# A change to a kernel

A Trainium2 kernel in raw Bass. Each change is traced through the code before it is run; then its result is given, and at the end why.

## The inputs

From the reference program:

~~~python
D_MODEL = 1024
BATCH = 1
SEQ = 256
DEPTH = 1
N_META = 16
BLOCK = 128
D_FF = 2816
EPS = 1e-6
NEG_INF = -1e30
MLA_HEADS = 8
MLA_Q_RANK = 256
MLA_KV_RANK = 128
MLA_NOPE_DIM = 64
MLA_ROPE_DIM = 32
MLA_QK_DIM = MLA_NOPE_DIM + MLA_ROPE_DIM
MLA_V_DIM = 64
ROPE_THETA = 10000.0
FOX_HEADS = 8
FOX_HEAD_DIM = 64
D_MIX = MLA_HEADS * MLA_V_DIM + FOX_HEADS * FOX_HEAD_DIM
IN_SPLITS = (MLA_Q_RANK, MLA_KV_RANK, MLA_ROPE_DIM, 3 * FOX_HEADS * FOX_HEAD_DIM, FOX_HEADS)
D_IN = sum(IN_SPLITS)
HG_HEADS = 8
HG_DK = 128
HG_DV = D_MODEL // HG_HEADS
HG_KW = HG_HEADS * HG_DK
HG_VW = HG_HEADS * HG_DV
HG_CHUNK = 32
CONV_WIDTH = D_MODEL
CONV_K = 31
IN_SIZES = (HG_KW, HG_KW, HG_VW, HG_VW, CONV_WIDTH, CONV_WIDTH, D_MODEL, D_MODEL)
IN_SPLITS_2 = tuple(int(s) for s in np.cumsum(IN_SIZES)[:-1])
N_IN = sum(IN_SIZES)
PEER_HEADS = 8
PEER_NKEYS = 128
PEER_EXPERTS = PEER_NKEYS * PEER_NKEYS
PEER_DQ = 256
PEER_TOPK = 16
PEER_BLOCK = 128
_drawn_inputs = setup_inputs
def setup_inputs(seed=0):
    out = dict(first_inputs(seed))
    for name, value in second_inputs(seed + 1).items():
        if name != "x":
            out[name + "_2"] = value
    return out
def setup_inputs(seed=0):
    import zlib
    import numpy as np
    out = dict(_drawn_inputs(seed))
    spreads = {}
    factors = {'g_ffn1': 5.328,
     'g_mix': 5.182,
     'g_cq': 8.0,
     'g_ckv': 8.0,
     'g_q_mla': 8.0,
     'g_k_mla': 8.0,
     'g_q_fox': 8.0,
     'g_k_fox': 8.0,
     'g_ffn2': 6.301,
     'ada_b_2': 3.912,
     'norm1_g_2': 8.0,
     'hg_norm_g_2': 45.881,
     'conv_b_2': 64.0,
     'conv_ln_g_2': 64.0,
     'conv_ln_b_2': 64.0,
     'norm2_g_2': 59.456,
     'final_g_2': 7.932}
    for name, (base, spread) in spreads.items():
        noise = np.random.default_rng([zlib.crc32(name.encode()), seed]).standard_normal(out[name].shape)
        drawn = base * np.exp(spread * noise) if base else spread * noise
        out[name] = jnp.asarray(drawn.astype(out[name].dtype))
    for name, factor in factors.items():
        out[name] = (out[name] * factor).astype(out[name].dtype)
    return out
~~~

## The kernel

This version passes the check below. Parts that the changes do not touch are left out, as marked.

~~~python
from contextlib import ExitStack
import numpy as np
import concourse.bass as bass
from concourse import mybir
F32 = mybir.dt.float32
F32R = mybir.dt.float32r
U32 = mybir.dt.uint32
ACT = mybir.ActivationFunctionType
ALU = mybir.AluOpType
AX_X = mybir.AxisListType.X
P = 128
D = 1024
KT = D // P
SEQ = 256
N_META = 16
T = N_META + SEQ
X0 = N_META
TT = SEQ // P
D_FF = 2816
FT = D_FF // P
EPS = 1e-6
HEADS = 8
QK = 96
NOPE = 64
ROPE = 32
HD = 64
PE_ROW = 64
FL_ROW = 96
CONV_K = 31
PAD = CONV_K - 1
TOPK = 16
NKEYS = 128
RING = 4
BLOCKS = 16
PIECE = BLOCKS * P
HALF = PIECE // 2
ADA_Q = 4
ADA_W = 6 * D // ADA_Q
WIDE = 64
ARENA_SLOTS = 11
SLOTS = ARENA_SLOTS + 2
HEAD_ROWS = TT * TOPK
ROWS = HEADS * HEAD_ROWS
GROUP = 4
SINGLE = ROWS - 3 * GROUP
GROUPS = [slice(n, n + GROUP) for n in range(0, SINGLE, GROUP)] + [slice(n, n + 1) for n in range(SINGLE, ROWS)]
RING_HEADS = [4, 5]
HALF_HEADS = {1: (4, 0), 3: (4, 1), 5: (5, 0), 7: (5, 1), 9: (6, 0), 11: (6, 1), 13: (7, 0), 15: (7, 1)}
FIRST_HEADS = 4
HEAD_SLOTS = [3, 4, 0, 8]
SLOT_ORDER = [1, 2, 5, 6, 7, 9, 10] + HEAD_SLOTS
GAIN_AFTER = 16
FINAL_STEPS = 5
HALF_D = D // 2
RESIDUAL_FROM = 44
DIAGS = 8
N_BLOCKS = NKEYS * NKEYS // P
W_IN_BLOCKS = 7
ADA_BLOCKS = 1
BEFORE_ADA = 24
FOX_SCALE = HD ** -0.5
MLA_SCALE = QK ** -0.5
NEG = -1e30
FFN_P = FT + FT * KT // BLOCKS
PARTS = [("ffn1", FFN_P), ("w_in", 8), ("w_out", 4), ("ffn2", FFN_P), ("z", 16), ("zi", 4), ("z_gate", 12),
         ("w_b", 4), ("w_a", 4), ("w_out_2", 4), ("wq", 8)]
BASE = {}
_at = 0
for _name, _n in PARTS:
    BASE[_name] = _at
    _at += _n
N_PIECES = _at
VECS = [("g_ffn1", 8), ("g_mix", 8), ("g_ffn2", 8), ("norm1", 8), ("lb0", 8), ("lb1", 8), ("hg_g", 8),
        ("conv_b", 8), ("ln_g", 8), ("ln_b", 8), ("norm2", 8), ("c", 8), ("ada_b", 48), ("g_cq", 2),
        ("g_ckv", 1), ("g_q", 1), ("g_k", 1), ("g_fq", 1), ("g_fk", 1), ("b_f", 1), ("conv_w", 8 * CONV_K)]
COL = {}
_at = 0
for _name, _n in VECS:
    COL[_name] = _at
    _at += _n
N_COLS = _at
CONSTS = [("ident", P), ("mean_d", P), ("mean_256", P), ("mean_128", P), ("mean_64", P), ("mean_96", P),
          ("ones", P), ("rot", P), ("cos", T), ("sin", T), ("neg_mask", P), ("iota", TOPK), ("sel", HEADS)]
CON = {}
_at = 0
for _name, _n in CONSTS:
    CON[_name] = (_at, _n)
    _at += _n
N_CONSTS = _at
LEVELS = [1, 2, 4, 8, 16, 32, 64, P]
def constants():
    c = np.zeros((P, N_CONSTS), np.float32)
    def put(name, a):
        at = CON[name][0]
        c[:a.shape[0], at:at + a.shape[1]] = a
    put("ident", np.eye(P, dtype=np.float32))
    for name, n in (("mean_d", D), ("mean_256", 256), ("mean_128", 128)):
        put(name, np.full((P, P), 1.0 / n, np.float32))
    put("mean_96", np.full((QK, QK), 1.0 / QK, np.float32))
    put("mean_64", np.kron(np.eye(2), np.full((HD, HD), 1.0 / HD)).astype(np.float32))
    put("ones", np.ones((P, P), np.float32))
    half = ROPE // 2
    rot = np.zeros((QK, QK), np.float32)
    for i in range(half):
        rot[NOPE + half + i, NOPE + i] = -1.0
        rot[NOPE + i, NOPE + half + i] = 1.0
    put("rot", rot)
    freq = (1.0 / (np.float32(10000.0) ** (np.arange(half, dtype=np.float32) / np.float32(half)))).astype(np.float32)
    ang = (np.arange(T, dtype=np.float32)[None, :] * freq[:, None]).astype(np.float32).astype(np.float64)
    cos = np.ones((QK, T), np.float32)
    sin = np.zeros((QK, T), np.float32)
    for at in (NOPE, NOPE + half):
        cos[at:at + half] = np.cos(ang)
        sin[at:at + half] = np.sin(ang)
    put("cos", cos)
    put("sin", sin)
    put("neg_mask", np.where(np.arange(P)[None, :] > np.arange(P)[:, None], NEG, 0.0).astype(np.float32))
    sel = np.zeros((P, HEADS), np.float32)
    for h in range(HEADS):
        sel[FL_ROW + h, h] = 1.0 / FOX_SCALE
    put("sel", sel)
    put("iota", np.broadcast_to(np.arange(TOPK, dtype=np.float32), (P, TOPK)))
    masks = np.zeros((P, len(LEVELS) - 1, 2, HD), np.uint32)
    s = np.arange(P)[:, None]
    for n, b in enumerate(LEVELS[:-1]):
        t = np.arange(P).reshape(-1, 2, b)[:, 1].reshape(1, HD)
        masks[:, n] = (s // b == t // b - 1)[:, None, :]
    return c, masks.reshape(P, -1)
def runs(base, n, peel=0):
    at, out = base, []
    while at < base + n:
        left = base + n - at
        if at % RING == 0 and left >= 2 * RING and at - base >= peel:
            out.append((at, left // RING))
            at += left // RING * RING
        else:
            out.append((at, 0))
            at += 1
    return out
def each_piece(eng, base, n, body, peel=0):
    for at, turns in runs(base, n, peel):
        if not turns:
            body(at, at % RING, at // RING)
            continue
        with eng.Fori(0, turns) as i:
            for slot in range(RING):
                body(i * RING + (at + slot), slot, i + at // RING)
def program(nc, a, out):
    ctx = ExitStack()
    with ctx:
        def sb(name, shape, dt=F32):
            return ctx.enter_context(nc.sbuf_tensor(name, shape, dt))
        def sem(name):
            return ctx.enter_context(nc.semaphore(name))
        pairs = nc.dram_tensor("pairs", (NKEYS * NKEYS, 2 * D), F32, kind="Internal").ap()
        ps = ctx.enter_context(nc.psum_tensor("ps", [P, 8, 512], F32))
        ring = sb("ring", [P, RING, PIECE])
        h = sb("h", [P, KT, T])
        u_all = sb("u", [P, KT * T])
        u = u_all[:, :].rearrange("p (k t) -> p k t", t=T)
        cols = sb("cols", [P, N_COLS])
        con = sb("con", [P, N_CONSTS])
        masks = sb("masks", [P, (len(LEVELS) - 1) * P], U32)
        rstd = sb("rstd", [P, T])
        silu_c = sb("silu_c", [P, KT])
        ada = sb("ada", [P, 48])
        lb = sb("lb", [P, 6, KT])
        gain1 = sb("gain1", [P, KT])
        gain2 = sb("gain2", [P, KT])
        eps = sb("eps", [P, 1])
        warm = sb("warm", [P, 1])[:, :]
        ARENA = 34816
        arena_at = -(-nc.sbuf_base // 32) * 32
        arena = sb("arena", [P, ARENA])
        spot = [0]
        def place(at=None):
            if at is not None:
                spot[0] = at
        def view(*shape):
            n = int(np.prod(shape))
            assert spot[0] + n <= ARENA, (spot[0], n)
            v = arena[:, spot[0]:spot[0] + n]
            spot[0] += n
            names = "abcd"[:len(shape)]
            if len(shape) == 1:
                return v
            return v.rearrange(f"p ({' '.join(names)}) -> p {' '.join(names)}",
                               **dict(zip(names, shape)))
        def parts(name, *shape):
            t = nc.alloc_sbuf_tensor_at(name, [P] + list(shape), F32R, offset=arena_at + 4 * spot[0])
            view(*shape)
            return t[:, :, :], t[:, :, :].bitcast(F32)
        def C(name):
            at, n = CON[name]
            return con[:, at:at + n]
        def V(name, k=0, n=1):
            return cols[:, COL[name] + k:COL[name] + k + n]
# ... lines 198 to 266 left out
        AT = view(HEADS, 3, P)
# ... lines 268 to 377 left out
        kn_done = sem("kn_done")
# ... lines 379 to 385 left out
        rope_step = sem("rope_step")
# ... lines 387 to 461 left out
        PROJ_BANKS = 6
        STAT_BANKS = [0, 0, 0, 0, 3]
        HEAD_BANKS = [3, 4, 5, 7]
        FK_BANKS = [2, 0, 1, 2]
        NORM_BANKS = [0, 1, 2, 6]
        GATES = [ACT.Silu, ACT.Sigmoid, ACT.Sigmoid]
        Z_BANKS = [4, 5, 6, 7]
        GATE_BANKS = [4, 5, 6]
        LN_BANK = 7
        LEVEL_BANKS = [2, 0]
        GAPS = [0]
        GAPS.append(BASE["ffn2"] - BASE["w_out"])
        GAPS.append(GAPS[1] + BASE["w_b"] - BASE["z_gate"])
        def half_number(part, piece, e):
            return (piece - GAPS[part]) * 2 + e
        def w_parts(part):
            return (late_hi, late_lo, late_hi_f) if part == 2 else (w_hi, w_lo, w_hi_f)
        def q_scale(hd, t):
            return qscale[:, t * HEADS + hd:t * HEADS + hd + 1] if hd < HEADS else FOX_SCALE
        NORM_COLS = [slice(0, T), slice(0, T), xc, xc, xc]
        Y_BANKS = [0, 2]
        RING_SLOTS = [(BASE["wq"] + hd - FIRST_HEADS) % RING for hd in RING_HEADS]
        SLOT_AT = SLOT_ORDER * 3 + [ARENA_SLOTS] + SLOT_ORDER + [ARENA_SLOTS + 1]
        while len(SLOT_AT) < ROWS:
            SLOT_AT.append(SLOT_AT[-SLOTS])
        TURN = [SLOT_AT[:n].count(SLOT_AT[n]) for n in range(ROWS)]
        def slot_of(n):
            at = SLOT_AT[n]
            return rows[:, at, :] if at < ARENA_SLOTS else ring[:, RING_SLOTS[at - ARENA_SLOTS], :]
        def landing(n):
            return row_in[SLOT_AT[n]], TURN[n] * 16 + 16
        def held_before(n):
            return max(i for i in range(n) if SLOT_AT[i] == SLOT_AT[n])
        def q_bank(hd):
            return 6 if hd >= FIRST_HEADS else hd % 2 * 2
        def q_pieces(hd):
            return 2 * hd + 2 * TT
        def score_pieces(hd):
            return hd + TT
# ... lines 501 to 551 left out
            def first_head(hd):
                sp.dma_start(rows[:, HEAD_SLOTS[hd], :], a["stream"][BASE["wq"] + hd]).then_inc(first_heads_in, 16)
# ... lines 554 to 617 left out
        def _(act):
            act.dma_start(con[:, :], a["con"]).then_inc(con_in, 16)
            act.dma_start(cols[:, :], a["cols"]).then_inc(cols_in, 16)
            def high(k, piece, slot, turn, e):
# ... lines 622 to 628 left out
            def high2(k, piece, slot, turn):
                for e in range(2):
                    high(k, piece + 2, (slot + 2) % RING, turn + (slot + 2) // RING, e)
# ... lines 632 to 636 left out
            def norm(n, between=()):
                c = NORM_COLS[n]
                w = c.stop - c.start
                if n == 0:
                    act.wait_ge(x_in, 16)
                    act.wait_ge(set_up, 1)
                dst = sq if n < 3 else sq2
                act.activation(warm, eps[:, :], ACT.Sqrt)
                for k in range(KT):
                    if n:
                        act.wait_ge(h_done, KT * (n - 1) + k + 1)
                    act.activation(dst[:, k, 0:w], h[:, k, c], ACT.Square).then_inc(sq_done, 1)
                for part in between:
                    part()
                act.wait_ge(ss_done, n + 1)
                act.activation(rstd[:, 0:w], ps[:, STAT_BANKS[n], 0:w], ACT.Sqrt, bias=eps[:, :]).then_inc(sqrt_done, 1)
            def ffn(k):
                base = BASE["ffn2" if k else "ffn1"]
                w = SEQ if k else T
                def body(piece, slot, turn):
                    act.wait_ge(half_used, half_number(k, piece, 1))
                    act.activation(act_g[:, slot, 0:w], ps[:, 2 * slot, 0:w], ACT.Silu).then_inc(silu_done, 1)
                    high2(k, piece, slot, turn)
                each_piece(act, base, FT, body, peel=0 if k else RING)
                each_piece(act, base + FT, FFN_P - FT - 1, lambda *piece: high2(k, *piece))
# ... lines 662 to 778 left out
            def forget_or_query(piece, slot, turn):
                z_copy((piece - BASE["z"]) * 2, ACT.Copy, piece, slot, turn)
            def gate_copy(i):
                act.wait_ge(z_mm, i + 1)
                act.activation(gates[:, i // KT, i % KT, :], ps[:, GATE_BANKS[i % 3], 0:SEQ], GATES[i // KT]).then_inc(z_ev, 1)
# ... lines 784 to 822 left out
            def late(n):
                piece = BASE["w_b"] + n // 2
                high(2, piece, piece % RING, piece // RING, n % 2)
# ... lines 826 to 860 left out
            def tok_copy(n):
                act.wait_ge(tok_mm, n + 1)
                act.activation(hf[:, n // 2, n % 2 * 512:n % 2 * 512 + 512], ps[:, 6 + n % 2, :], ACT.Copy).then_inc(tok_ev, 1)
            def gate_exp(hd):
                act.wait_ge(gate_sub, hd + 1)
                act.activation(own_gate, own_gate, ACT.Exp).then_inc(gate_e, 1)
# ... lines 867 to 871 left out
            def first_scores(t):
                act.wait_ge(sc_mm, t + 1)
                act.activation(own_scores[:, t].rearrange("p e n -> p (e n)"), ps[:, 4, t * SEQ:(t + 1) * SEQ], ACT.Copy
                               ).then_inc(sc_ev, 1)
            def shifted(k):
                act.wait_ge(u_scaled, KT + k + 1)
                act.activation(u[:, k, 0:SEQ], u[:, k, 0:SEQ], ACT.Identity, bias=ada[:, 24 + k:25 + k]).then_inc(u_done, 1)
# ... lines 879 to 883 left out
            def score_copy(hd):
                act.wait_ge(sc_mm, score_pieces(hd))
                act.activation(scores[:, hd].rearrange("p t e n -> p (t e n)"), ps[:, 4 + hd % 2, :], ACT.Copy
                               ).then_inc(sc_ev, 1)
# ... lines 888 to 902 left out
            def mean_root(t):
                act.wait_ge(fin_step, FINAL_STEPS * t + 3)
                act.activation(fin[:, 2 * t + 1:2 * t + 2], fin[:, 2 * t:2 * t + 1], ACT.Sqrt, bias=eps[:, :],
                               scale=1.0 / D).then_inc(fin_act, 1)
# ... lines 907 to 944 left out
        def _(dve):
            steps = {}
            def then(ins, s):
                steps[s.name] = steps.get(s.name, 0) + 1
                ins.then_inc(s, 1)
                dve.wait_ge(s, steps[s.name])
# ... lines 951 to 953 left out
            then(dve.tensor_tensor(lb[:, 2], V("lb1", 0, KT), lb[:, 0], ALU.subtract), lb_step)
            def norm(n, gain, shift=None, split=True):
                c = NORM_COLS[n]
                w = c.stop - c.start
                def u_low(k):
                    dve.wait_ge(u_hi_done, KT * n + k + 1)
                    dve.tensor_tensor(u_lo[:, k, 0:w], u[:, k, 0:w], u_hi_f[:, k, 0:w], ALU.subtract).then_inc(u_lo_done, 1)
                def shifted(k):
                    dve.wait_ge(u_scaled, KT * (n - 3) + k + 1)
                    dve.tensor_scalar(u[:, k, 0:w], u[:, k, 0:w], shift(k), None, ALU.add).then_inc(u_done, 1)
                dve.wait_ge(sqrt_done, n + 1)
                dve.reciprocal(rstd[:, 0:w], rstd[:, 0:w]).then_inc(rstd_done, 1)
                dve.wait_ge(rstd_done, n + 1)
                for k in range(KT):
                    ins = dve.scalar_tensor_tensor(u[:, k, 0:w], h[:, k, c], gain(k), rstd[:, 0:w], ALU.mult, ALU.mult)
                    if shift is None:
                        ins.then_inc(u_done, 1)
                        if k >= 2:
                            u_low(k - 2)
                    else:
                        ins.then_inc(u_scaled, 1)
                        if k:
                            shifted(k - 1)
                        if split and k >= 3:
                            u_low(k - 3)
                if shift is not None:
                    shifted(KT - 1)
                if split:
                    for k in range(KT - 2 if shift is None else KT - 3, KT):
                        u_low(k)
            def low(k, piece, slot):
                half = slot % 2 * 2
                dve.wait_ge(hi_done, half_number(k, piece, 1))
                dve.tensor_tensor(w_lo[:, half, :], ring[:, slot, 0:HALF], w_hi_f[:, half, :], ALU.subtract).then_inc(lo_done, 1)
            def low2(k, piece, slot):
                low(k, piece + 2, (slot + 2) % RING)
# ... lines 990 to 994 left out
            def ffn(k):
                base = BASE["ffn2" if k else "ffn1"]
                w = SEQ if k else T
                def body(piece, slot):
                    f = piece - (base - FT * k)
                    g = act_g[:, slot, 0:w]
                    dve.wait_ge(silu_done, f + 1)
                    dve.wait_ge(half_used, half_number(k, piece, 2))
                    dve.tensor_tensor(g, g, ps[:, 2 * slot + 1, 0:w], ALU.mult).then_inc(glu_made, 1)
                    dve.wait_ge(glu_made, f + 1)
                    dve.tensor_copy(glu_hi[:, bass.ds(piece - base, 1), 0:w].rearrange("p o t -> p (o t)"), g).then_inc(glu_high, 1)
                    dve.wait_ge(glu_high, f + 1)
                    dve.tensor_tensor(glu_lo[:, bass.ds(piece - base, 1), 0:w].rearrange("p o t -> p (o t)"), g,
                                      glu_hi_f[:, bass.ds(piece - base, 1), 0:w].rearrange("p o t -> p (o t)"), ALU.subtract
                                      ).then_inc(glu_done, 1)
                    low2(k, piece, slot)
                if k:
                    each_piece(dve, base, FT, lambda piece, slot, turn: body(piece, slot))
                    for piece in range(base + FT, base + FFN_P - 1):
                        low2(k, piece, piece % RING)
                else:
                    n = FT // (2 * RING)
                    with dve.Fori(0, n) as i:
                        for j in range(2 * RING):
                            body(i * (2 * RING) + j, j % RING)
                            if j % 2:
                                ada_add(i, j // 2)
                    for piece in range(n * 2 * RING, FFN_P):
                        if piece < FT:
                            body(piece, piece % RING)
                        elif piece < FFN_P - 1:
                            low2(k, piece, piece % RING)
                        if piece % 2 and piece < KT * ADA_Q:
                            ada_add(piece // (2 * RING), piece % (2 * RING) // 2)
                c = slice(0, T) if k == 0 else xc
                for m in range(KT):
                    dve.wait_ge(down_done, KT * k + m + 1)
                    dve.scalar_tensor_tensor(h[:, m, c], ps[:, m, 0:w], 0.5, h[:, m, c], ALU.mult, ALU.add
                                             ).then_inc(h_done, 1)
                low2(k, base + FFN_P - 1, (base + FFN_P - 1) % RING)
# ... lines 1035 to 1099 left out
            for hd in range(HEADS):
                dve.wait_ge(kn_mm, hd + 1)
                dve.wait_ge(rope_step, 3 * (4 + hd) + 3)
                dve.tensor_tensor(km[0:QK, hd, :], km[0:QK, hd, :], ps[0:QK, NORM_BANKS[hd % 4], 0:T], ALU.mult
                                  ).then_inc(kn_done, 1)
            dve.wait_ge(f_ln, 1)
# ... lines 1106 to 1154 left out
            TAPS = 2 * (CONV_K - 1)
            tap = [0]
            def unit_made(pair):
                both = slice(2 * pair, 2 * pair + 2)
                dve.wait_ge(z_ev, 4 * (pair + 1))
                dve.tensor_tensor(pad_glu[:, both, PAD:PAD + SEQ], z[:, 0, both], z[:, 1, both], ALU.mult).then_inc(pad_done, 1)
# ... lines 1161 to 1189 left out
            def blocks(x, b, e):
                v = x.rearrange("p h t -> p (h t)").rearrange("p (n e b) -> p n e b", e=2, b=b)
                return v[:, :, e, :]
            def last(x, b, e):
                v = x.rearrange("p h t -> p (h t)").rearrange("p (n e b) -> p n e b", e=2, b=b)
                return v[:, :, e, b - 1:b].broadcast_to([P, KT * SEQ // (2 * b), b])
# ... lines 1196 to 1277 left out
            def tile_made(name, m):
                dve.wait_ge(half_used, half_number(2, BASE[name], m + 1))
# ... lines 1280 to 1288 left out
            def merged_low(m):
                dve.wait_ge(m_hi_done, m + 1)
                dve.tensor_tensor(m_lo[:, m, :], gates[:, 1, m, :], m_hi_f[:, m, :], ALU.subtract).then_inc(m_lo_done, 1)
# ... lines 1292 to 1324 left out
            def step(ins):
                ins.then_inc(tk, 1)
                count[0] += 1
            def passed():
                dve.wait_ge(tk, count[0])
# ... lines 1330 to 1335 left out
            def without(chains, rests):
                for (v, _, src), rest in zip(chains, rests):
                    step(dve.match_replace(rest, v[:, 0:8], src, -3.0e38))
            def of(tiles):
                return slice(tiles[0], tiles[-1] + 1)
            def square(tiles):
                return [P, len(tiles), TOPK, TOPK]
# ... lines 1343 to 1430 left out
            def squared(t):
                then(dve.tensor_tensor_reduce(hf[:, t, :], acc[:, t, :], acc[:, t, :], 1.0, 0.0, ALU.mult, ALU.add,
                                              fin[:, 2 * t:2 * t + 1]), fin_step)
            def scaled(t):
                dve.wait_ge(fin_act, t + 1)
                if t == 0:
                    dve.wait_ge(final_in, 16)
                then(dve.reciprocal(fin[:, 8 + t:9 + t], fin[:, 2 * t + 1:2 * t + 2]), fin_step)
                then(dve.scalar_tensor_tensor(acc[:, t, :], acc[:, t, :], fin[:, 8 + t:9 + t], final_g, ALU.mult, ALU.mult),
                     fin_step)
            for t in range(TT):
                for part in (choose_halves, choose_rest, choose_sums, choose_index):
                    part(0, [t])
            dve.wait_ge(tok_ev, 4)
            parts = (choose_halves, choose_rest, choose_sums, choose_index)
            for g, group in enumerate(GROUPS):
                hd, at = divmod(g, HEAD_ROWS // GROUP)
                for n in range(group.start, group.stop):
                    dot(n)
                    if n == group.start and g and n <= SINGLE:
                        weights(g - 1)
                    if n >= SINGLE:
                        weights(g)
                    if n == ROWS - 11:
                        gained(0)
                    if n == ROWS - 10:
                        added(0)
                    if n == ROWS - 9:
                        squared(0)
                    if n == ROWS - 6:
                        scaled(0)
                if g == 0:
                    gate_made(0)
                if hd < HEADS - 1:
                    if at < len(parts):
                        parts[at](hd + 1)
                    if at == len(parts):
                        gate_made(hd + 1)
            def last_half(half):
                c = slice(half * HALF_D, (half + 1) * HALF_D)
                if half:
                    dve.wait_ge(row_summed, ROWS)
                else:
                    dve.wait_ge(first_half, 1)
                    dve.wait_ge(tok_mm, 4 * TT)
                then(dve.tensor_tensor(acc[:, 1, c], ps[:, Y_BANKS[1] + half, :], y_gain[:, c], ALU.mult), fin_step)
                then(dve.tensor_tensor(acc[:, 1, c], acc[:, 1, c], ps[:, 6 + half, :], ALU.add), fin_step)
            for half in range(2):
                last_half(half)
            for half in range(2):
                c = slice(half * HALF_D, (half + 1) * HALF_D)
                then(dve.tensor_tensor(hf[:, 1, c], acc[:, 1, c], final_g[:, c], ALU.mult), fin_step)
            dve.wait_ge(fin_act, 2)
            then(dve.reciprocal(fin[:, 9:10], fin[:, 7:8]), fin_step)
            dve.wait_ge(end_act, 3)
            dve.tensor_scalar(acc[:, 1, 0:HALF_D], hf[:, 1, 0:HALF_D], fin[:, 9:10], None, ALU.mult).then_inc(half_out, 1)
        @block.tensor
        def _(pe):
            def parts_ready(k, piece, e):
                if e:
                    pe.wait_ge(used, piece + 1)
                else:
                    pe.wait_ge(lo_done, piece + (1 - GAPS[k]))
            def split_tile(dst, k, piece, slot, e, w, ready=None, x=(u_hi, u_lo)):
                half = slot % 2 * 2 + e
                hi, lo, _ = w_parts(k)
                parts_ready(k, piece, e)
                for b in range(KT):
                    if ready:
                        ready(b)
                    block = slice(b * P, (b + 1) * P)
                    pe.matmul(dst, hi[:, half, block], x[0][:, b, 0:w], start=(b == 0), stop=False)
                    pe.matmul(dst, hi[:, half, block], x[1][:, b, 0:w], start=False, stop=False)
                    mm = pe.matmul(dst, lo[:, half, block], x[0][:, b, 0:w], start=False, stop=(b == KT - 1))
                mm.then_inc(half_used, 1)
            def blk(slot, b):
                return ring[:, slot, b * P:(b + 1) * P]
            LAG = 3
            def square_mean(n, k):
                w = NORM_COLS[n].stop - NORM_COLS[n].start
                src = sq if n < 3 else sq2
                pe.wait_ge(sq_done, KT * n + k + 1)
                mm = pe.matmul(ps[:, STAT_BANKS[n], 0:w], C("mean_d"), src[:, k, 0:w], start=(k == 0), stop=(k == KT - 1))
                if k == KT - 1:
                    mm.then_inc(ss_done, 1)
            def norm(n, first=0):
                for k in range(first, KT):
                    square_mean(n, k)
            def ffn(k):
                base = BASE["ffn2" if k else "ffn1"]
                w = SEQ if k else T
                def up(piece, slot, turn):
                    f = piece - (base - FT * k)
                    if not (k == 0 and isinstance(piece, int) and piece < RING):
                        pe.wait_ge(glu_done, f - (RING - 1))
                    first = isinstance(piece, int) and piece == base
                    if k and isinstance(piece, int) and piece == base + 2:
                        pe.wait_ge(ada_done, 1)
                    for e in range(2):
                        split_tile(ps[:, 2 * slot + e, 0:w], k, piece, slot, e, w,
                                   (lambda b: pe.wait_ge(u_lo_done, KT * 2 * k + b + 1)) if first and e == 0 else None)
                each_piece(pe, base, FT, up, peel=0 if k else RING)
                def sums_by_age():
                    for age in range(RING):
                        pe.wait_ge(glu_done, FT * (k + 1) - (RING - 1) + age)
                        slot = (base + FT - RING + age) % RING
                        yield from (2 * slot, 2 * slot + 1)
                def down(piece, slot, turn):
                    f = (piece - (base + FT)) * 2
                    for e in range(2):
                        half = slot % 2 * 2 + e
                        parts_ready(k, piece, e)
                        first = isinstance(f, int) and f + e == 0
                        hi = glu_hi[:, bass.ds(f + e, 1), 0:w].rearrange("p o t -> p (o t)")
                        lo = glu_lo[:, bass.ds(f + e, 1), 0:w].rearrange("p o t -> p (o t)")
                        for m in sums_by_age() if first else range(KT):
                            block = slice(m * P, (m + 1) * P)
                            pe.matmul(ps[:, m, 0:w], w_hi[:, half, block], hi, start=first, stop=False)
                            pe.matmul(ps[:, m, 0:w], w_hi[:, half, block], lo, start=False, stop=False)
                            mm = pe.matmul(ps[:, m, 0:w], w_lo[:, half, block], hi, start=False, stop=False)
                        mm.then_inc(half_used, 1)
                each_piece(pe, base + FT, FFN_P - FT - 1, down, peel=1)
                last = base + FFN_P - 1
                for e in range(2):
                    parts_ready(k, last, e)
                for m in range(KT):
                    block = slice(m * P, (m + 1) * P)
                    for e in range(2):
                        half = last % 2 * 2 + e
                        hi, lo = glu_hi[:, FT - 2 + e, 0:w], glu_lo[:, FT - 2 + e, 0:w]
                        pe.matmul(ps[:, m, 0:w], w_hi[:, half, block], hi, start=False, stop=False)
                        pe.matmul(ps[:, m, 0:w], w_hi[:, half, block], lo, start=False, stop=False)
                        mm = pe.matmul(ps[:, m, 0:w], w_lo[:, half, block], hi, start=False, stop=(e == 1))
                    mm.then_inc(down_done, 1)
                    if m >= LAG:
                        square_mean(2 * k + 1, m - LAG)
                pe.wait_ge(down_done, KT * (k + 1))
                pe.sem_inc(half_used, 1)
                pe.sem_inc(half_used, 1)
            def ada_sums(first, end):
                pe.wait_ge(ada_step, KT * ADA_Q + ADA_Q)
                flat = ada_acc.rearrange("p q w -> p (q w)")
                for m in range(first, end):
                    mm = pe.matmul(ps[:, 1, m:m + WIDE], flat[:, m * P:(m + 1) * P], C("ones")[:, 0:WIDE], start=True, stop=True)
                mm.then_inc(ada_mm, 1)
            def keep_warm(n):
                for i in range(n):
                    pe.matmul(ps[:, 7, 0:SEQ], C("mean_d"), con[:, 0:SEQ], start=True, stop=True)
            pe.wait_ge(con_in, 16)
            norm(0)
            keep_warm(7)
            ffn(0)
            norm(1, KT - LAG)
            keep_warm(9)
            def token_tiles(first, n):
                return [(first + s * P, min(P, T - first - s * P)) for s in range(n)]
            for p in range(6):
                piece = BASE["w_in"] + p
                for e in range(2):
                    i = 2 * p + e
                    if i >= PROJ_BANKS:
                        pe.wait_ge(proj_ev, i - PROJ_BANKS + 1)
                    split_tile(ps[:, i % PROJ_BANKS, 0:T], 0, piece, piece % RING, e, T,
                               (lambda b: pe.wait_ge(u_lo_done, KT + b + 1)) if i == 0 else None)
                if p == 2:
                    pe.wait_ge(proj_ev, 3)
                    for k in range(2):
                        pe.matmul(ps[:, 6, 0:T], C("mean_256"), lat_sq[:, k, :], start=(k == 0), stop=(k == 1))
                    pe.matmul(ps[:, 7, 0:T], C("mean_128"), lat_sq[:, 2, :], start=True, stop=True).then_inc(lat_mm, 1)
            pe.wait_ge(proj_ev, 9)
            for p in range(2):
                piece = BASE["w_in"] + 6 + p
                for e in range(2):
                    half = piece % 2 * 2 + e
                    parts_ready(0, piece, e)
                    for b in range(2):
                        k = p * 4 + e * 2 + b
                        wide = slice(b * 512, (b + 1) * 512)
                        for t, (at, n) in enumerate(token_tiles(0, 3)):
                            pe.matmul(ps[0:n, t, :], u_hi[:, k, at:at + n], w_hi[:, half, wide], start=(k == 0), stop=False)
                            pe.matmul(ps[0:n, t, :], u_lo[:, k, at:at + n], w_hi[:, half, wide], start=False, stop=False)
                            mm = pe.matmul(ps[0:n, t, :], u_hi[:, k, at:at + n], w_lo[:, half, wide], start=False, stop=(k == KT - 1))
                    mm.then_inc(half_used, 1)
            pe.wait_ge(proj_ev, 12)
            pe.wait_ge(lat_sqrt, 2)
            two = C("mean_64").rearrange("p (e d) -> p d e", e=2)[:, 0:WIDE // 2, :]
            for kind, tiles in ((0, token_tiles(X0, 2)), (1, token_tiles(0, 3))):
                for s, (at, n) in enumerate(tiles):
                    for j in range(4):
                        col = 16 * kind + s * 8 + j * 2
                        mm = pe.matmul(ps[0:n, 6, col:col + WIDE].rearrange("p (d e) -> p d e", e=2), sq[:, 4 * kind + j, at:at + n],
                                       two, start=True, stop=True)
            mm.then_inc(fstat_mm, 1)
            pe.wait_ge(small_in, 16 * 3)
            pe.wait_ge(lat_done, 3)
            for b in range(4):
                for i in range(2):
                    hd = 2 * b + i
                    for k in range(2):
                        mm = pe.matmul(ps[0:QK, HEAD_BANKS[b], i * SEQ:(i + 1) * SEQ], wuq[:, k, hd * QK:(hd + 1) * QK],
                                       cqn[:, k, :], start=(k == 0), stop=(k == 1))
                mm.then_inc(q_raw_mm, 1)
            def spread(dst, rms, kind, j, tiles):
                for s, (at, n) in enumerate(tiles):
                    for e in range(2):
                        col = 16 * kind + s * 8 + j * 2 + e
                        mm = pe.matmul(dst[HD * e:HD * e + HD, s * P:s * P + n], rms[0:n, col:col + 1].broadcast_to([n, HD]),
                                       ident[0:n, 0:n], start=True, stop=True)
                return mm
            def fox_query(j):
                mm = spread(ps[:, j // 2, j % 2 * SEQ:j % 2 * SEQ + SEQ], frms, 0, j, token_tiles(X0, 2))
                if j % 2:
                    mm.then_inc(fq_mm, 1)
            def fox_key(j):
                if j:
                    pe.wait_ge(fox_done, (4, 8, 9)[j - 1])
                spread(ps[:, FK_BANKS[j], :], frms, 1, j, token_tiles(0, 3)).then_inc(fk_mm, 1)
            def mla_key(hd):
                if hd < 4:
                    pe.wait_ge(q_raw_ev, hd + 1)
                else:
                    pe.wait_ge(k_raw_ev, hd - 3)
                pe.matmul(ps[0:NOPE, HEAD_BANKS[hd % 4], 0:T], wuk[:, hd * NOPE:(hd + 1) * NOPE], ckvn, start=True, stop=True
                          ).then_inc(k_raw_mm, 1)
            pe.wait_ge(frec, 1)
            pe.wait_ge(fv_ev, 3)
            for j in range(4):
                fox_query(j)
                mla_key(j)
            for j in range(4):
                fox_key(j)
                mla_key(4 + j)
            for b in range(4):
                pe.wait_ge(k_raw_ev, 5 + b)
                pe.matmul(ps[0:QK, HEAD_BANKS[b], :], C("rot")[0:QK, 0:QK],
                          qm[0:QK, 2 * b:2 * b + 2, :].rearrange("p a t -> p (a t)"), start=True, stop=True).then_inc(qrot_mm, 1)
            def key_rotated(hd):
                pe.wait_ge(rope_step, 3 * hd + 1)
                pe.matmul(ps[0:QK, HEAD_BANKS[hd % 4], 0:T], C("rot")[0:QK, 0:QK], km[0:QK, hd, :], start=True, stop=True
                          ).then_inc(krot_mm, 1)
            pe.wait_ge(fstat_sqrt, 2)
            pe.wait_ge(kpe_done, 2)
            one = C("mean_96")[0:QK, 0:WIDE]
            for s, (at, n) in enumerate(token_tiles(0, 2)):
                for hd in range(HEADS):
                    pe.matmul(ps[0:n, 6, s * 8 + hd:s * 8 + hd + WIDE], qsq[0:QK, hd, at:at + n], one, start=True, stop=True)
                key_rotated(s)
            for s, (at, n) in enumerate(token_tiles(0, 3)):
                if s:
                    key_rotated(1 + s)
                for hd in range(HEADS):
                    col = 16 + s * 8 + hd
                    mm = pe.matmul(ps[0:n, 6, col:col + WIDE], ksq[0:QK, hd, at:at + n], one, start=True, stop=True)
            mm.then_inc(mstat_mm, 1)
            def key_norm(hd):
                if hd >= 4:
                    pe.wait_ge(kn_done, hd - 3)
                for s, (at, n) in enumerate(token_tiles(0, 3)):
                    col = 16 + s * 8 + hd
                    mm = pe.matmul(ps[0:QK, NORM_BANKS[hd % 4], at:at + n], mrms[0:n, col:col + 1].broadcast_to([n, QK]),
                                   ident[0:n, 0:n], start=True, stop=True)
                mm.then_inc(kn_mm, 1)
            pe.wait_ge(fox_done, 12)
            for t, (at, n) in enumerate(token_tiles(0, 3)):
                mm = pe.matmul(ps[0:n, t, :], ckvn[:, at:at + n], wuv, start=True, stop=True)
            mm.then_inc(vm_mm, 1)
            for hd in range(4, HEADS):
                key_rotated(hd)
            pe.wait_ge(mrec2, 1)
            pe.wait_ge(vm_ev, 3)
            for hd in range(HEADS):
                key_norm(hd)
            pe.wait_ge(kn_done, HEADS)
            units = 2 * HEADS * TT
            def scores_of(n):
                hd, t = divmod(n, TT)
                keys_n = X0 + P * (t + 1)
                q = slice(t * P, (t + 1) * P)
                dst = ps[:, n % 3, 0:keys_n]
                if n >= 3:
                    pe.wait_ge(exp_done, n - 2)
                if hd < HEADS:
                    pe.matmul(dst, qm[0:QK, hd, q], km[0:QK, hd, 0:keys_n], start=True, stop=False)
                else:
                    f = hd - HEADS
                    if f + t == 0:
                        pe.wait_ge(cum_done, 3)
                    pe.matmul(dst, fqz[:, f, q], fk[:, f // 2, 0:keys_n], start=True, stop=False)
                    pe.matmul(dst, cumz[:, X0 + t * P:X0 + (t + 1) * P], C("sel")[:, f:f + 1].broadcast_to([P, keys_n]), start=False, stop=False)
                    pe.matmul(dst, C("sel")[:, f:f + 1].broadcast_to([P, P]), ncumz[:, 0:keys_n], start=False, stop=False)
                pe.matmul(ps[:, n % 3, keys_n - P:keys_n], ident, C("neg_mask"), start=False, stop=True).then_inc(s_mm, 1)
            def turn_probs(n):
                t = n % TT
                full = t + 1
                bank = 3 + n % 2
                pe.wait_ge(p_done, n + 1)
                if n >= 2:
                    pe.wait_ge(pT_ev, n - 1)
                for s in range(full):
                    pe.transpose(ps[:, bank, s * P:(s + 1) * P], probs[:, n % 4, s * P:(s + 1) * P], ident)
                pe.transpose(ps[0:N_META, bank, full * P:(full + 1) * P],
                             probs[:, n % 4, full * P:full * P + N_META], ident).then_inc(pT_mm, 1)
            def weigh(n):
                hd, t = divmod(n, TT)
                full = t + 1
                v = (vM if hd < HEADS else vF)
                pair = (hd % HEADS) // 2
                c = slice(pair * P, pair * P + P)
                pe.wait_ge(pT_ev, n + 1)
                if n >= 2:
                    pe.wait_ge(o_ev, n - 1)
                for s in range(full):
                    pe.matmul(ps[:, 5 + n % 2, 0:P], v[:, s, c], probsT[:, n % 2, s, :], start=(s == 0), stop=False)
                pe.matmul(ps[:, 5 + n % 2, 0:P], v[0:N_META, full, c], probsT[0:N_META, n % 2, full, :],
                          start=False, stop=True).then_inc(o_mm, 1)
            scores_of(0)
            scores_of(1)
            for n in range(units):
                if n + 2 < units:
                    scores_of(n + 2)
                turn_probs(n)
                if n:
                    weigh(n - 1)
            weigh(units - 1)
            pe.wait_ge(o_ev, units)
            for p in range(4):
                piece = BASE["w_out"] + p
                slot = piece % RING
                pe.wait_ge(landed[slot], piece // RING * 16 + 16)
                for e in range(2):
                    m = 2 * p + e
                    for b in range(KT):
                        mm = pe.matmul(ps[:, m, 0:SEQ], blk(slot, e * KT + b), oT[:, b, 0:SEQ], start=(b == 0), stop=(b == KT - 1))
                    mm.then_inc(wo_mm, 1)
                pe.wait_ge(wo_mm, 2 * p + 2)
                pe.sem_inc(used, 1)
            norm(2)
            ada_sums(0, 24)
            ffn(1)
            norm(3, KT - LAG)
            ada_sums(24, 48)
            def z_piece(piece, slot, turn):
                m = (piece - BASE["z"]) * 2
                for e in range(2):
                    if not isinstance(m, int) or m + e >= 4:
                        pe.wait_ge(z_ev, m + e - 3)
                    first = isinstance(m, int) and m + e == 0
                    split_tile(ps[:, Z_BANKS[slot % 2 * 2 + e], 0:SEQ], 1, piece, slot, e, SEQ,
                               (lambda b: pe.wait_ge(u_lo_done, 3 * KT + b + 1)) if first else None)
            each_piece(pe, BASE["z"], 16, z_piece, peel=2)
            pe.wait_ge(ada_done, 4)
            for p in range(4):
                piece = BASE["zi"] + p
                slot = piece % RING
                for e in range(2):
                    half = slot % 2 * 2 + e
                    parts_ready(1, piece, e)
                    for b in range(2):
                        k = p % 2 * 4 + 2 * e + b
                        block = slice(b * 512, (b + 1) * 512)
                        for t in range(TT):
                            dst = ps[:, t * 2 + p // 2, :]
                            c = slice(t * P, (t + 1) * P)
                            pe.matmul(dst, u_hi[:, k, c], w_hi[:, half, block], start=(k == 0), stop=False)
                            pe.matmul(dst, u_hi[:, k, c], w_lo[:, half, block], start=False, stop=False)
                            mm = pe.matmul(dst, u_lo[:, k, c], w_hi[:, half, block], start=False, stop=(k == KT - 1))
                    mm.then_inc(half_used, 1)
            def gate_piece(p):
                piece = BASE["z_gate"] + p
                slot = piece % RING
                pe.wait_ge(landed[slot], piece // RING * 16 + 16)
                for e in range(2):
                    i = 2 * p + e
                    pe.wait_ge(z_ev, 4 * KT + max(i - 2, 0))
                    for b in range(KT):
                        mm = pe.matmul(ps[:, GATE_BANKS[i % 3], 0:SEQ], blk(slot, e * KT + b), u[:, b, 0:SEQ],
                                       start=(b == 0), stop=(b == KT - 1))
                    mm.then_inc(z_mm, 1)
                pe.wait_ge(z_mm, 2 * p + 2)
                pe.sem_inc(used, 1)
            def level(n):
                pe.wait_ge(lev_in, 2 * n + 1)
                if n >= 2:
                    pe.wait_ge(lev_out, n)
                kk = k_even[:, n % 2] if n else key
                bank = LEVEL_BANKS[n % 2]
                for hd in range(HEADS):
                    if LEVELS[n] < P:
                        for half in range(TT):
                            at = hd * TT + half
                            mm = pe.matmul(ps[:, bank + at // 8, at % 8 * HD:at % 8 * HD + HD], kk[:, hd, half * P:half * P + P],
                                           q_odd[:, n % 2, at * HD:at * HD + HD], start=True, stop=True)
                    else:
                        mm = pe.matmul(ps[:, bank + hd // 4, hd % 4 * P:hd % 4 * P + P], kk[:, hd, 0:P],
                                       q_odd[:, n % 2, hd * P:hd * P + P], start=True, stop=True)
                mm.then_inc(lev_mm, 1)
            gate_piece(0)
            pe.wait_ge(zi_ev, 4)
            pe.wait_ge(qk_done, 1)
            for hd in range(HEADS):
                for t in range(TT):
                    mm = pe.matmul(ps[:, 1, hd * TT + t:hd * TT + t + WIDE], qk[:, hd, t * P:(t + 1) * P], C("ones")[:, 0:WIDE],
                                   start=True, stop=True)
            mm.then_inc(diag_mm, 1)
            pe.wait_ge(f_done, KT + 1)
            level(0)
            gate_piece(1)
            gate_piece(2)
            pe.wait_ge(lev_out, 1)
            for n in range(1, 4):
                level(n)
                gate_piece(1 + 2 * n)
                gate_piece(2 + 2 * n)
            level(4)
            for m in range(KT):
                pe.wait_ge(conv_step, (m // 2 + 1) * (2 * CONV_K) - 1 + m % 2)
                mm = pe.matmul(ps[:, LN_BANK, 0:SEQ], C("mean_d"), z[:, 0, m, :], start=(m == 0), stop=(m == KT - 1))
            mm.then_inc(ln_mm, 1)
            level(5)
            gate_piece(9)
            pe.wait_ge(ln_act, 1)
            for m in range(KT):
                mm = pe.matmul(ps[:, LN_BANK, 0:SEQ], C("mean_d"), sq2[:, m, :], start=(m == 0), stop=(m == KT - 1))
            mm.then_inc(ln_mm, 1)
            level(6)
            gate_piece(10)
            level(7)
            gate_piece(11)
            pe.wait_ge(lev_out, len(LEVELS) + 1)
            for hd in range(HEADS):
                c = slice(hd * P, hd * P + P)
                at = hd % 2 * SEQ
                pe.matmul(ps[:, hd // 2, at:at + P], zi[:, 0, c], AT[:, hd, 0, :], start=True, stop=True)
                pe.matmul(ps[:, hd // 2, at + P:at + 2 * P], zi[:, 0, c], AT[:, hd, 2, :], start=True, stop=False)
                mm = pe.matmul(ps[:, hd // 2, at + P:at + 2 * P], zi[:, 1, c], AT[:, hd, 1, :], start=False, stop=True)
                if hd % 2:
                    mm.then_inc(oh_mm, 1)
            def output_squares():
                pe.wait_ge(oh_ev, 8)
                for t in range(TT):
                    for hd in range(HEADS):
                        mm = pe.matmul(ps[:, 0, t * HEADS + hd:t * HEADS + hd + WIDE], sq2[:, hd, t * P:(t + 1) * P],
                                       C("mean_128")[:, 0:WIDE], start=True, stop=True)
                mm.then_inc(on_mm, 1)
            def last_product(name, first, x, ready=None):
                for m in range(KT):
                    piece = BASE[name] + m // 2
                    if first + m < 4:
                        pe.wait_ge(z_ev, 7 * KT)
                    elif first < 2 * KT or m < 4:
                        pe.wait_ge(dense_ev, first + m - 3)
                    else:
                        pe.wait_ge(h_done, 3 * KT + m - 3)
                    split_tile(ps[:, Z_BANKS[m % 4], 0:SEQ], 2, piece, piece % RING, m % 2, SEQ, x=x,
                               ready=(lambda b: pe.wait_ge(ready, b + 1)) if m == 0 and ready else None)
                    if name == "w_b" and m == 0:
                        output_squares()
                    if name == "w_b" and m == 1:
                        pe.wait_ge(on_rec, 1)
                        for hd in range(HEADS):
                            for t in range(TT):
                                mm = pe.matmul(ps[:, hd // 2, hd % 2 * SEQ + t * P:hd % 2 * SEQ + t * P + P],
                                               o_rms[:, t * HEADS + hd:t * HEADS + hd + 1].broadcast_to([P, P]), ident,
                                               start=True, stop=True)
                            if hd % 2:
                                mm.then_inc(on_mm, 1)
                    if name == "w_out_2" and m >= LAG - 1:
                        square_mean(4, m - (LAG - 1))
            pe.wait_ge(cv_lo_done, 1)
            last_product("w_b", 0, (cv_hi, cv_lo))
            last_product("w_a", KT, (o_hi, o_lo), o_lo_done)
            last_product("w_out_2", 2 * KT, (m_hi, m_lo), m_lo_done)
            norm(4, KT - (LAG - 1))
            pe.wait_ge(keys_in, 16)
            def tok_turn(n):
                t, half = n // 2, n % 2
                if n >= 2:
                    pe.wait_ge(tok_ev, n - 1)
                for i in range(4):
                    mm = pe.transpose(ps[:, 6 + half, i * P:(i + 1) * P], u[:, half * 4 + i, t * P:(t + 1) * P], ident)
                mm.then_inc(tok_mm, 1)
            def residual_turn(n):
                t, half = n // 2, n % 2
                if n == 0:
                    pe.wait_ge(sc_ev, score_pieces(HEADS - 1))
                    pe.wait_ge(tok_ev, 6)
                for i in range(4):
                    mm = pe.transpose(ps[:, 4 + n, i * P:(i + 1) * P], h[:, half * 4 + i, X0 + t * P:X0 + (t + 1) * P], ident)
                mm.then_inc(tok_mm, 1)
            def scores_with(hd, t):
                for e in range(2):
                    mm = pe.matmul(ps[:, 4 + hd % 2, (t * 2 + e) * NKEYS:(t * 2 + e + 1) * NKEYS],
                                   qh[:, hd % 2, e, t * P:(t + 1) * P], keys[:, hd * 2 + e, :], start=True, stop=True)
                return mm
            def head_block(hd, b):
# ... lines 1926 to 1935 left out
            def first_scores(t):
                pe.wait_ge(q_ev, 2 * t + 2)
                scores_with(0, t).then_inc(sc_mm, 1)
# ... lines 1939 to 1957 left out
            def gain_turn():
                pe.wait_ge(q_ev, q_pieces(HEADS - 1))
                for k in range(KT):
                    mm = pe.matmul(ps[:, 6 + k // 4, k % 4 * P:k % 4 * P + P], ada[:, 40 + k:41 + k].broadcast_to([P, P]), ident,
                                   start=True, stop=True)
                mm.then_inc(gain_mm, 1)
            def weigh_rows(g):
# ... lines 1965 to 1999 left out
def _blocks(w):
    k, m = w.shape
    return w.reshape(k // P, P, m // P, P).transpose(0, 2, 1, 3)
def _pieces(blocks):
    n = blocks.shape[0]
    return blocks.reshape(n // BLOCKS, BLOCKS, P, P).transpose(0, 2, 1, 3).reshape(n // BLOCKS, P, PIECE)
def _by_output(w):
    b = _blocks(w)
    return _pieces(b.transpose(1, 0, 2, 3).reshape(-1, P, P))
def _by_input(w):
    return _pieces(_blocks(w).reshape(-1, P, P))
def _wide(w):
    k, m = w.shape
    b = w.reshape(k // P, P, m // 512, 4, P).transpose(2, 0, 3, 1, 4)
    return _pieces(b.reshape(-1, P, P))
def layout(x):
    f = {k: np.asarray(v) for k, v in x.items()}
    def ffn(n):
        g, up, dn = f[f"w{n}_gate"][0], f[f"w{n}_up"][0], f[f"w{n}_down"][0]
        gu = np.stack([_blocks(g).transpose(1, 0, 2, 3), _blocks(up).transpose(1, 0, 2, 3)], 1)
        return np.concatenate([_pieces(gu.reshape(-1, P, P)), _by_input(dn)])
# ... lines 2021 to 2035 left out
    def put(name, v):
        v = v.reshape(-1, P).T
        cols[:, COL[name]:COL[name] + v.shape[1]] = v
# ... lines 2039 to 2051 left out
    wukv = f["w_ukv"][0].reshape(P, HEADS, NOPE + HD)
    con, masks = constants()
    tokens = np.concatenate([f["meta_tokens"], f["x"][0]], 0)
    return {
        "x_t": tokens.T.reshape(KT, P, T).transpose(1, 0, 2),
        "stream": stream, "ada": ada, "cols": cols, "con": con, "masks": masks,
        "wuq": f["w_uq"][0].reshape(2, P, HEADS * QK).transpose(1, 0, 2),
        "wuk": wukv[:, :, :NOPE].reshape(P, HEADS * NOPE),
# ... lines 2060 to 2063 left out
def kernel(**inputs):
# ... lines 2065 to 2068 left out
    args = {k[3:]: nc.dram_tensor(k, v.shape, mybir.dt.from_np(v.dtype), kind="ExternalInput").ap()
            for k, v in arrays.items()}
    out = nc.dram_tensor("out", (1, SEQ, D), F32, kind="ExternalOutput").ap()
# ... lines 2072 to 2075 left out
~~~

## The check

Each version is built for the chip and then run in the instruction-level simulator with its race detector on. The run must end, and the outputs must be finite and agree with the reference within bounds. A version can fail by a data race, a semaphore race, a deadlock, NaN or inf, wrong values, a read of memory that it has not written, or a refusal by the build. The simulator fills memory that was never written with NaN and refuses most reads of bytes that still belong to an earlier tile.

## Change 1, to the kernel above

~~~diff
--- before.py
+++ after.py
@@ -37,6 +37,7 @@
 ADA_Q = 4
 ADA_W = 6 * D // ADA_Q
 WIDE = 64
+KEPT = 224
 ARENA_SLOTS = 11
 SLOTS = ARENA_SLOTS + 2
 HEAD_ROWS = TT * TOPK
@@ -1578,10 +1579,10 @@
                     pe.matmul(ps[:, 7, 0:SEQ], C("mean_d"), con[:, 0:SEQ], start=True, stop=True)
             pe.wait_ge(con_in, 16)
             norm(0)
-            keep_warm(7)
+            keep_warm(9)
             ffn(0)
             norm(1, KT - LAG)
-            keep_warm(9)
+            keep_warm(12)
             def token_tiles(first, n):
                 return [(first + s * P, min(P, T - first - s * P)) for s in range(n)]
             for p in range(6):
@@ -1699,6 +1700,9 @@
             pe.wait_ge(mrec2, 1)
             pe.wait_ge(vm_ev, 3)
             for hd in range(HEADS):
+                if hd == 3:
+                    for i in range(3):
+                        pe.matmul(ps[:, NORM_BANKS[3], T:T + KEPT], C("mean_d"), con[:, 0:KEPT], start=True, stop=True)
                 key_norm(hd)
             pe.wait_ge(kn_done, HEADS)
             units = 2 * HEADS * TT
@@ -1769,6 +1773,7 @@
             ffn(1)
             norm(3, KT - LAG)
             ada_sums(24, 48)
+            keep_warm(5)
             def z_piece(piece, slot, turn):
                 m = (piece - BASE["z"]) * 2
                 for e in range(2):
~~~

### Trace

1. Hunks in order.
   - `KEPT = 224` is a new constant.
   - `keep_warm(7)` becomes `keep_warm(9)` before `ffn(0)`, and `keep_warm(9)` becomes `keep_warm(12)` after `norm(1, KT - LAG)`. Both write PSUM bank 7, columns 0:256.
   - At `hd == 3` of the key-norm loop, three matmuls are added into `ps[:, NORM_BANKS[3], T:T + KEPT]`: bank 6, all 128 partitions.
   - `keep_warm(5)` is added after `ada_sums(24, 48)`: bank 7.
   - No semaphore is touched, and no buffer is added.

2. Operands. `C("mean_d")` is `con[:, 128:256]`, the stationary operand, 128 by 128. The moving operand is `con[:, 0:224]`, all float32. `con` arrives in one DMA counted by `con_in`, and `pe.wait_ge(con_in, 16)` precedes everything on this queue. The host array is `np.zeros` filled in, so every byte is finite. T = 16 + 256 = 272, so the output covers columns 272 to 495 of a 512-column bank: one bank, 224 columns, legal. `con` is its own tensor outside the arena, and later code still reads `mean_d` from it.

3. First `keep_warm(9)`. `norm(0)` accumulates in bank 0 (`STAT_BANKS[0]`), which ACT then reads for the root. Bank 7 is a different bank. No earlier printed access touches bank 7. The next writer is piece 3 of `ffn(0)`: slot 3, e = 1, bank 2*3+1 = 7, on the same engine, with `start=(b == 0)`. The Trainium skill's PSUM page says matmuls start and complete in program order, so two more fillers cannot land after it.

4. `keep_warm(12)`. Is DVE possibly still reading bank 7 for m = 7 of the down product? The chain runs backward: `norm(1, 5)` ends with `square_mean(1, 7)`, which waits `sq_done` at 8 + 7 + 1 = 16. ACT's sixteenth square waits `h_done` at 8*0 + 7 + 1 = 8, which is incremented by the DVE instruction that reads `ps[:, 7, 0:w]`. That read has completed before any filler. ACT's statistics read is of bank 0. The next use of bank 7 is the `mean_128` matmul at p == 2, again on PE with `start=True`.

5. `keep_warm(5)`. The same question after `ffn(1)`: `norm(3, 5)` ends with a wait on `sq_done` at 24 + 8 = 32. That square waits `h_done` at 8*2 + 8 = 24, the last DVE read of bank 7 in `ffn(1)`. `STAT_BANKS[3]` is 0 and `ada_sums` writes bank 1, so the concurrent readers are in those banks. Bank 7 is next written by `z_piece` m = 3 (`Z_BANKS[3]`), by PE with a fresh start. Consumers of z wait on counts raised by `split_tile`, not by fillers.

6. Bank 6 at `hd == 3`: the riskiest place, since the filler reaches partitions 96 to 127 while `key_norm` writes only `0:QK`, i.e. 0 to 95. Earlier contents are the q and k square means, columns 0 to about 103. Their reader lines are left out. They feed `mrms`, which `key_norm(0)` consumes after `pe.wait_ge(mrec2, 1)`. `key_norm(3)` itself overwrites bank 6 columns 0:272 in quadrants 0 to 2. Any token-tile reader starts at partition 0, so a reader still live would meet that write too. The wait stands ahead of the whole loop, hence ahead of the filler.

7. Other traffic during the filler. DVE multiplies for heads 0 to 2 read banks 0, 1, 2; rope work reads `HEAD_BANKS` 3, 4, 5, 7. None is bank 6. DVE reads bank 6 only after `dve.wait_ge(kn_mm, hd + 1)` with hd = 3, value 4. That increment sits on the last matmul of `key_norm(3)`, behind the fillers in order. At hd = 7 the filler does not recur, and `kn_done` at 4 guards the rewrite.

8. Accumulate bits. The filler's start clears bits over bank 6 in all four quadrants. Is a group open there? No: the mean matmuls and every `key_norm` matmul are `start=True, stop=True`. The later `weigh` into bank 6 begins with `start=(s == 0)`, so it overwrites. `key_norm(3)` writes columns 0:272 while the filler holds 272:496, so the values DVE reads over 0:T are untouched.

9. Weighing up: no wait, increment or consumed value changes, so deadlock and wrong values have no route. The riskiest access is the full-height bank 6 write, closed by `pe.wait_ge(mrec2, 1)` before it and by `kn_mm` after it. The residual doubt is the unseen statistics readers. The forecast is a pass.

Verdict before the run: it passes the check (chance of passing: 95 in 100).

### Result

The version passed the check. It also gave the right result on a Trainium2 chip.

## Why change 1 passed

A near version failed with a data race:

~~~text
PsumBankConflict: PSUM bank conflict (core 0): DVE READ(ps) and the earlier PE WRITE(ps) both use PSUM bank 6, partitions 0-31, and nothing orders them: the earlier instruction is PE instruction #2138 and engine DVE is only synchronized with PE instructions through #2135.
Prior Instruction I-9425 :  PE Matmult out=[dt.float32@ps_set+3344:[[4096, 128], [1, 224]]] in=[dt.float32@con_set:[[1720, 128], [1, 224]], dt.float32@con_set+128:[[1720, 128], [1, 128]]] start_tensor_calc=True stop_tensor_calc=True tile_size=(128, 128) tile_position=(0, 0) 
[cut]
~~~

From that version to this one:

~~~diff
--- before.py
+++ after.py
@@ -1701,5 +1701,5 @@
             pe.wait_ge(vm_ev, 3)
             for hd in range(HEADS):
-                if hd == 4:
+                if hd == 3:
                     for i in range(3):
                         pe.matmul(ps[:, NORM_BANKS[3], T:T + KEPT], C("mean_d"), con[:, 0:KEPT], start=True, stop=True)
~~~

The easiest place to break is PSUM bank 6 during the key norms. The filler writes `ps[:, NORM_BANKS[3], T:T + KEPT]`, columns 272 to 495, on all partitions, and DVE multiplies `km` by columns 0:272 of the same bank for heads 3 and 7. Disjoint columns do not help: the Trainium skill's PSUM page states the rule by bank and 32-partition quadrant.

At `if hd == 3:` the filler precedes `key_norm(3)` in the PE queue. Its last matmul raises `kn_mm` to 4, and DVE passes `dve.wait_ge(kn_mm, hd + 1)` only then. Matmuls complete in order, so the fillers are done. For head 7, `kn_done` at 4 guards the rewrite.

The near version has `if hd == 4:`. There the matmul that raises `kn_mm` to 4 stands before the fillers in the queue, so DVE may pass its wait while they run; `key_norm(4)`'s wait on `kn_done` comes after them and asks only for 1, the head 0 multiply. The message fits: the write at element 3344 is 6 * 512 + 272; it is PE #2138, while DVE is synchronised only through #2135. That makes three fillers, 2136 to 2138, and #2135 likely the last matmul of `key_norm(3)`. The DVE side is not printed as an instruction; likely it is the head 3 multiply. A chip run of that version: not run.

The trace in hindsight. The forecast was right. Step 7 decided it: the `kn_mm` increment for head 3 sits behind the fillers in the PE queue, which is exactly what the near version loses. Step 6 rested on left-out reader lines of the bank 6 square means, tied to `mrec2` by inference; the passing run settles in the simulator that no unordered reader was left. Step 7 also took the rope work's banks from `HEAD_BANKS`, with its DVE lines partly left out. Steps 4 and 5 recount correctly: `sq_done` 16 and 32, `h_done` 8 and 24. The chip run gave the right result, as the result states.

To carry over. When filler matmuls are added to a PSUM bank that another engine reads, check that they issue before the matmul whose increment releases that reader, or behind a wait for the reader's end; unused columns of the same bank and quadrants are no protection.
